# A change to a kernel

A Trainium2 kernel in raw Bass. Each change is traced through the code before it is run; then its result is given, and at the end why.

## The inputs

From the reference program:

~~~python
D_MODEL = 1024
BATCH = 1
SEQ = 1024
DEPTH = 1
N_META = 16
BLOCK_Q = 128
HEAD_DIM = 64
N_HEADS_DIFF = 8
DIFF_V_DIM = 2 * HEAD_DIM
D_QK_DIFF = 2 * N_HEADS_DIFF * HEAD_DIM
D_DIFF = N_HEADS_DIFF * DIFF_V_DIM
N_HEADS_SB = 16
D_SB = N_HEADS_SB * HEAD_DIM
D_FF = 4 * D_MODEL
ROPE_THETA = 10000.0
EPS = 1e-6
IN_SIZES = [D_QK_DIFF, D_QK_DIFF, D_DIFF, D_SB, D_SB, D_SB, D_MODEL, D_MODEL]
D_IN = sum(IN_SIZES)
kernel_name = "hybrid_diffattn_stickbreaking_gated"
_drawn_inputs = setup_inputs
def setup_inputs(seed: int = 0) -> dict:
    key = jax.random.key(seed)
    ks = jax.random.split(key, 16)
    nrm = jax.random.normal
    f32 = jnp.float32
    return {
        "x": nrm(ks[0], (BATCH, SEQ, D_MODEL), f32),
        "meta_tokens": nrm(ks[1], (N_META, D_MODEL), f32),
        "norm_mix_g": 1.0 + 0.02 * nrm(ks[2], (DEPTH, D_MODEL), f32),
        "w_in": nrm(ks[3], (DEPTH, D_MODEL, D_IN), f32) * D_MODEL ** -0.5,
        "lambda_q1": 0.1 * nrm(ks[4], (DEPTH, HEAD_DIM), f32),
        "lambda_k1": 0.1 * nrm(ks[5], (DEPTH, HEAD_DIM), f32),
        "lambda_q2": 0.1 * nrm(ks[6], (DEPTH, HEAD_DIM), f32),
        "lambda_k2": 0.1 * nrm(ks[7], (DEPTH, HEAD_DIM), f32),
        "subln_g": 1.0 + 0.02 * nrm(ks[8], (DEPTH, DIFF_V_DIM), f32),
        "w_out_a": nrm(ks[9], (DEPTH, D_DIFF, D_MODEL), f32) * D_DIFF ** -0.5,
        "w_out_b": nrm(ks[10], (DEPTH, D_SB, D_MODEL), f32) * D_SB ** -0.5,
        "w_out": nrm(ks[11], (DEPTH, D_MODEL, D_MODEL), f32) * D_MODEL ** -0.5,
        "norm_mlp_g": 1.0 + 0.02 * nrm(ks[12], (DEPTH, D_MODEL), f32),
        "w_up": nrm(ks[13], (DEPTH, D_MODEL, D_FF), f32) * D_MODEL ** -0.5,
        "w_down": nrm(ks[14], (DEPTH, D_FF, D_MODEL), f32) * D_FF ** -0.5,
        "norm_final_g": 1.0 + 0.02 * nrm(ks[15], (D_MODEL,), f32),
    }
def setup_inputs(seed=0):
    import zlib
    import numpy as np
    out = dict(_drawn_inputs(seed))
    spreads = {}
    factors = {'norm_mix_g': 3.14,
     'lambda_k1': 4.285,
     'lambda_q2': 4.548,
     'subln_g': 18.262,
     'norm_mlp_g': 10.147,
     'norm_final_g': 22.929}
    for name, (base, spread) in spreads.items():
        noise = np.random.default_rng([zlib.crc32(name.encode()), seed]).standard_normal(out[name].shape)
        drawn = base * np.exp(spread * noise) if base else spread * noise
        out[name] = __import__('jax').numpy.asarray(drawn.astype(out[name].dtype))
    for name, factor in factors.items():
        out[name] = (out[name] * factor).astype(out[name].dtype)
    return out
~~~

## The kernel

This version passes the check below. Parts that the changes do not touch are left out, as marked.

~~~python
from contextlib import ExitStack
import math
import numpy as np
import concourse.bass as bass
from concourse import mybir
F32 = mybir.dt.float32
F32R = mybir.dt.float32r
ALU = mybir.AluOpType
ACT = mybir.ActivationFunctionType
AXX = mybir.AxisListType.X
P = 128
BANK = 512
D = 1024
KT = D // P
META = 16
SEQ = 1024
L = META + SEQ
HD = 64
# ... lines 19 to 22 left out
SCALE = 1.0 / math.sqrt(HD)
# ... lines 24 to 30 left out
QT = SEQ // P
# ... lines 32 to 44 left out
    def sb(self, name, shape, dt=F32):
        return self.ctx.enter_context(self.nc.sbuf_tensor(name, shape, dt))
# ... lines 47 to 51 left out
def stage_norm(nc, ps, x, meta, norm_g, ident, hn_hi, hn_lo):
    with Scratch(nc) as s:
# ... lines 54 to 62 left out
        inverted, scaled = s.sem("n_inverted"), s.sem("n_scaled")
# ... lines 64 to 70 left out
        with nc.Block() as block:
            @block.sync
            def _(sp):
                sp.dma_start(xt[0:META, QT, :], meta).then_inc(loaded[QT], 16)
# ... lines 75 to 81 left out
            def _(act):
                for n, t in enumerate(order):
# ... lines 84 to 87 left out
                    act.activation(sq[0:m, :], xt[0:m, t, :], ACT.Square,
                                   accum_out=ssum[0:m, t:t + 1]).then_inc(summed, 1)
# ... lines 90 to 92 left out
                for n, (kt, c0, w, tiles) in enumerate(groups):
                    act.wait_ge(turned, n + 1)
                    act.activation(hn_hi[:, kt, c0:c0 + w], ps[n % 8][:, 0:w], ACT.Copy,
                                   scale=g[:, kt:kt + 1]).then_inc(hi_done, 1)
            @block.vector
            def _(dve):
                for n, t in enumerate(order):
                    m = META if t == QT else P
                    dve.wait_ge(summed, n + 1)
                    dve.tensor_scalar(ssum[0:m, t:t + 1], ssum[0:m, t:t + 1], 1.0 / D, EPS,
                                      ALU.mult, ALU.add).then_inc(mean_eps, 1)
                    dve.wait_ge(rooted, n + 1)
                    dve.reciprocal(rstd[0:m, t:t + 1], rstd[0:m, t:t + 1]).then_inc(inverted, 1)
                    dve.wait_ge(inverted, n + 1)
                    dve.tensor_scalar(xt[0:m, t, :], xt[0:m, t, :], rstd[0:m, t:t + 1], None,
                                      ALU.mult).then_inc(scaled, 1)
                dve.wait_ge(g_loaded, 16)
                for n, (kt, c0, w, tiles) in enumerate(groups):
                    dve.wait_ge(hi_done, n + 1)
                    dve.scalar_tensor_tensor(out=hn_lo[:, kt, c0:c0 + w], in0=ps[n % 8][:, 0:w],
                                             scalar=g[:, kt:kt + 1], in1=hn_hi[:, kt, c0:c0 + w],
                                             op0=ALU.mult, op1=ALU.subtract).then_inc(lo_done, 1)
# ... lines 115 to 125 left out
def product3(pe, bank, w_hi, w_lo, x_hi, x_lo, kts, first=True, last=True):
# ... lines 127 to 131 left out
def stage_channels(nc, ps, tag, w_in, cols, chunk_lists, hn_hi, hn_lo, rope, store, gate=None):
# ... lines 133 to 136 left out
    with Scratch(nc) as s:
# ... lines 138 to 156 left out
        with nc.Block() as block:
# ... lines 158 to 234 left out
            def _(pool):
                def body(u):
                    for c, (w, t0, n) in enumerate(chunks):
                        pool.wait_ge(swapped, u * C + (c + 1))
                        pool.tensor_tensor(rot2[:, c, 0:n], swp[:, c, 0:n], sin[:, t0:t0 + n],
                                           ALU.mult).then_inc(sin_done, 1)
# ... lines 241 to 245 left out
            def _(dve):
# ... lines 247 to 250 left out
                def times_cos(u, c):
# ... lines 252 to 254 left out
                    dve.tensor_tensor(rot[:, c, 0:n], ps[c][:, 0:n], cos[:, t0:t0 + n],
                                      ALU.mult).then_inc(cos_done, 1)
# ... lines 257 to 306 left out
def stage_values(nc, ps, w_in, hn_hi, hn_lo, v_dram):
# ... lines 308 to 310 left out
    with Scratch(nc) as s:
# ... lines 312 to 320 left out
        def rows(t):
            return (0, META) if t == QT else (META + t * P, P)
# ... lines 323 to 400 left out
def score_chunks(i):
    w = META + P * (i + 1)
    return {1: [(0, w)], 2: [(0, w // 2), (w // 2, w - w // 2)], 3: K_CHUNKS}[-(-w // BANK)]
# ... lines 404 to 406 left out
CHUNKS_BEFORE = [sum(len(score_chunks(j)) for j in range(i)) for i in range(QT + 1)]
GROUPS_BEFORE = [sum(len(turn_groups(j)) for j in range(i)) for i in range(QT + 1)]
CPU = 2 * CHUNKS_BEFORE[QT]
GPH = GROUPS_BEFORE[QT]
def key_col(tile):
    return 0 if tile == 0 else META + P * (tile - 1)
def chunk_no(i, h, c):
    return 2 * CHUNKS_BEFORE[i] + h * len(score_chunks(i)) + c
# ... lines 415 to 433 left out
class UnitBuffers:
    def __init__(self, s, tag, v_parts):
# ... lines 436 to 438 left out
        self.k = [[[s.sb(f"{tag}_k{p}{h}{x}", [P, L], F32R) for x in range(2)] for h in range(2)] for p in range(2)]
# ... lines 440 to 444 left out
    def load(self, sp, u, p, q_dram, k_dram, v_dram, v_unit0):
# ... lines 446 to 448 left out
                for half in range(2):
                    sp.dma_start(words(self.k[p][h][x][half * HD:(half + 1) * HD, :]), k_dram[u, h, x]).then_inc(self.loaded[p], 16)
        for a, b, n in self.v_parts:
            sp.dma_start(words(self.v[p][0:META, 0, b:b + n]),
                         v_dram[u + v_unit0, 0:META, a:a + n]).then_inc(self.loaded[p], 16)
# ... lines 454 to 470 stand in the diff
        o_norm = s.sb("d_o_norm", [P, BANK])
        o_hi, o_lo = s.sb("d_o_hi", [P, 2, BANK], F32R), s.sb("d_o_lo", [P, 2, BANK], F32R)
        ones = s.sb("d_ones", [P, P])
        lam_in = s.sb("d_lam_in", [1, 4, HD])
        lam_t = s.sb("d_lam_t", [1, HD])
        lam_s = s.sb("d_lam_s", [1, 8])
        neg_lam = s.sb("d_neg_lam", [P, 1])
# ... lines 478 to 481 left out
        scored, copied, shifted, exped = s.sem("d_scored"), s.sem("d_copied"), s.sem("d_shifted"), s.sem("d_exped")
        inverted, coef_done, scaled, mixed = s.sem("d_inverted"), s.sem("d_coef_done"), s.sem("d_scaled"), s.sem("d_mixed")
# ... lines 484 to 488 left out
        def slot(i, j):
            chunks = [] if i is None else [(h, c) + kc for h in range(2) for c, kc in enumerate(score_chunks(i))]
            groups = [] if j is None else list(enumerate(turn_groups(j)))
            if not chunks:
                return [], [("group", g) for g in groups]
# ... lines 494 to 499 stand in the diff
            unit(0, 0, 0, True)
            unit(0, 1, 1, False)
            with eng.Fori(1, UNITS // 2) as v:
                unit(v, 0, v * 2, False)
                unit(v, 1, v * 2 + 1, False)
            flush(UNITS - 1)
        with nc.Block() as block:
# ... lines 507 to 530 left out
            def _(pe):
                def score(p, u, i, h, c, k0, n):
                    no = chunk_no(i, h, c)
                    bank = S_BANKS[no % 4]
                    pe.wait_ge(copied, u * CPU + (no + 1))
                    q = ub.q[p][h][:, i * P:(i + 1) * P]
                    last = c == len(score_chunks(i)) - 1
                    pe.matmul(bank[:, 0:n], q, ub.k[p][h][1][:, k0:k0 + n], start=True, stop=False)
                    mm = pe.matmul(bank[:, 0:n], q, ub.k[p][h][0][:, k0:k0 + n], start=False, stop=not last)
                    if last:
                        mm = pe.matmul(bank[:, n - P:n], ident_r[:, :], mask_r[:, :], start=False, stop=True)
                    mm.then_inc(scored, 1)
                def turn(u, i, n, tiles):
                    no = GROUPS_BEFORE[i] + n
                    if n == 0:
                        pe.wait_ge(mixed, u * QT + (i + 1))
# ... lines 547 to 553 stand in the diff
                    at = pair % 2
                    def tile(t):
                        if t == 0:
                            pe.wait_ge(at_lo_done, u * GPH + (2 + GROUPS_BEFORE[2 * pair + 2]))
                            pe.wait_ge(o_copied, u * 4 + (pair + 1))
                        q0 = P if t == n_t - 1 else 0
                        v_hi, v_lo = ub.v[p][:, t, 0:P], ub.v[p][:, t, P:2 * P]
                        o = PV_BANK[:, q0:2 * P]
                        pe.matmul(o, v_lo, at_hi[:, at, t, q0:2 * P], start=(t == 0), stop=False)
                        pe.matmul(o, v_hi, at_lo[:, at, t, q0:2 * P], start=False, stop=False)
                        mm = pe.matmul(o, v_hi, at_hi[:, at, t, q0:2 * P], start=False, stop=(t == n_t - 1))
                        if t == n_t - 1:
                            mm.then_inc(pv_done, 1)
                    return tile, n_t
                def sums(u, half):
# ... lines 569 to 579 stand in the diff
                        if kind == "chunk":
                            score(p, u, i, *x)
                        else:
                            turn(lu, j, *x)
                        upto = (n + 1) * n_t // len(items)
                        for t in range(done, upto):
                            tile(t)
# ... lines 587 to 599 stand in the diff
                    tile, n_t = values(u % 2, u, 3)
                    for t in range(n_t):
                        tile(t)
                    sums(u, 1)
                pe.wait_ge(prep, 5)
                run(pe, unit, flush)
# ... lines 606 to 637 stand in the diff
                    m, q0, at = len(tiles), (i % 2) * P, i // 2 % 2
                    dve.wait_ge(at_hi_done, u * GPH + (no + 1))
                    dve.tensor_tensor(at_lo[:, at, tiles[0]:tiles[0] + m, q0:q0 + P],
                                      T_BANKS[no % 2][:, 0:m * P].rearrange("p (t c) -> p t c", c=P),
                                      at_hi[:, at, tiles[0]:tiles[0] + m, q0:q0 + P],
                                      ALU.subtract).then_inc(at_lo_done, 1)
                def square(u, half):
                    dve.wait_ge(o_copied, u * 4 + (2 * half + 3))
                    dve.tensor_tensor(o_sq[:, :], o_raw[:, half * BANK:(half + 1) * BANK],
                                      o_raw[:, half * BANK:(half + 1) * BANK], ALU.mult).then_inc(squared, 1)
                def normalise(u, half):
                    dve.wait_ge(o_chain, (u * 2 + half) * 2 + 2)
                    dve.scalar_tensor_tensor(out=o_norm[:, :], in0=o_raw[:, half * BANK:(half + 1) * BANK],
                                             scalar=g8[:, 0:1], in1=o_rstd[:, :], op0=ALU.mult,
                                             op1=ALU.mult).then_inc(normed, 1)
                    dve.wait_ge(o_hi_done, u * 2 + (half + 1))
                    dve.wait_ge(o_stored[half], u * 32 + 32)
                    dve.tensor_tensor(o_lo[:, half, :], o_norm[:, :], o_hi[:, half, :], ALU.subtract).then_inc(o_lo_done, 1)
                def step(u, i, mu, m, lu, j):
                    for half, items in enumerate(slot(i, j)):
                        if m is not None:
                            invert(mu, m, half)
                        for kind, x in groups_later(items):
                            if kind == "chunk":
                                copy_scores(u, i, *x)
                            else:
                                low(lu, j, *x)
                        if i is not None:
                            shift(u, i, half)
                    if m is not None:
# ... lines 668 to 683 stand in the diff
                    normalise(u, 0)
                    square(u, 1)
                    normalise(u, 1)
                ub.zero_meta(dve, prep)
                dve.memset(ones[:, :], 1.0).then_inc(prep, 1)
                dve.memset(eps[:, :], EPS).then_inc(prep, 1)
                dve.wait_ge(small_loaded, 16 * 5)
                dve.tensor_scalar(g8[:, :], g8[:, :], 1.0 - LAM_INIT, None, ALU.mult).then_inc(prep, 1)
                for n in range(2):
                    dve.tensor_tensor(lam_in[:, 2 * n, :], lam_in[:, 2 * n, :], lam_in[:, 2 * n + 1, :],
                                      ALU.mult).then_inc(lam_ready, 1)
# ... lines 695 to 700 left out
                dve.wait_ge(lam_spread, 1)
                dve.sem_inc(copied, 4)
                dve.sem_inc(at_lo_done, 2)
                dve.sem_inc(o_lo_done, 2)
                run(dve, unit, flush)
# ... lines 706 to 715 stand in the diff
                    if n == 0 and i % 2 == 0:
                        act.wait_ge(pv_done, u * 4 + (i // 2 + 1))
                    act.wait_ge(turned, u * GPH + (no + 1))
                    act.activation(at_hi[:, at, tiles[0]:tiles[0] + m, q0:q0 + P],
                                   T_BANKS[no % 2][:, 0:m * P].rearrange("p (t c) -> p t c", c=P),
                                   ACT.Copy).then_inc(at_hi_done, 1)
                def copy_out(u, q):
                    act.wait_ge(pv_done, u * 4 + (q + 3))
                    act.wait_ge(o_lo_done, u * 2 + (q // 2 + 1))
                    act.activation(o_raw[:, q * 2 * P:(q + 1) * 2 * P], PV_BANK[:, 0:2 * P], ACT.Copy).then_inc(o_copied, 1)
                def out_rstd(u, half):
                    act.wait_ge(summed, u * 2 + (half + 1))
                    act.wait_ge(normed, u * 2 + (half + 1))
                    act.activation(o_rstd[:, :], SUM_BANK[:, :], ACT.Ln, bias=eps[:, 0:1], scale=1.0 / P).then_inc(o_chain, 1)
                    act.wait_ge(o_chain, (u * 2 + half) * 2 + 1)
                    act.activation(o_rstd[:, :], o_rstd[:, :], ACT.Exp, scale=-0.5).then_inc(o_chain, 1)
                def out_high(u, half):
                    act.wait_ge(normed, u * 2 + (half + 2))
                    act.wait_ge(o_stored[half], u * 32 + 32)
                    act.activation(o_hi[:, half, :], o_norm[:, :], ACT.Copy).then_inc(o_hi_done, 1)
                def step(eu, e, lu, j):
                    for half, items in enumerate(slot(e, j)):
                        if e is not None:
                            exp(eu, e, half)
                        for kind, x in items:
                            if kind == "group":
# ... lines 742 to 759 stand in the diff
                    out_rstd(u, 0)
                    out_high(u, 0)
                    copy_out(u, 3)
                    out_rstd(u, 1)
                    out_high(u, 1)
# ... lines 765 to 770 left out
                act.activation(lam_s[:, 2:4], lam_s[:, 0:2], ACT.Exp).then_inc(prep_exp, 1)
                for half in range(2):
                    act.sem_inc(o_stored[half], 32)
                run(act, unit, flush)
            @block.gpsimd
            def _(pool):
                pool.wait_ge(lam_ready, 6)
# ... lines 778 to 786 stand in the diff
    LAG, RING = 3, 4
    S_BANKS, T_BANKS, PV_BANKS = ps[0:4], ps[4:6], ps[6:8]
    GPU = 2 * GPH
    with Scratch(nc) as s:
        ub = UnitBuffers(s, "s", [(0, 0, 2 * P)])
        take = s.sb("s_take", [P, RING, L])
        leave = s.sb("s_leave", [P, RING, L])
        one = s.sb("s_one", [P, L])
# ... lines 795 to 809 left out
        def slot(n, j):
            chunks = [] if n is None else [("chunk", (c,) + kc) for c, kc in enumerate(score_chunks(n // 2))]
            groups = [] if j is None else [("group", x) for x in enumerate(turn_groups(j // 2))]
# ... lines 813 to 820 left out
        with nc.Block() as block:
# ... lines 822 to 842 left out
            def _(pe):
                def score(p, u, n_item, c, k0, n):
                    i, h = n_item // 2, n_item % 2
                    no = chunk_no(i, h, c)
                    bank = S_BANKS[no % 4]
                    pe.wait_ge(split, u * CPU + (no + 1))
                    q = ub.q[p][h][:, i * P:(i + 1) * P]
                    last = c == len(score_chunks(i)) - 1
                    pe.matmul(bank[:, 0:n], q, ub.k[p][h][1][:, k0:k0 + n], start=True, stop=False)
                    mm = pe.matmul(bank[:, 0:n], q, ub.k[p][h][0][:, k0:k0 + n], start=False, stop=not last)
# ... lines 853 to 855 left out
                def turn(u, n_item, g, tiles):
                    if g == 0:
                        pe.wait_ge(taken, u * ITEMS + (n_item + 1))
                    no = group_no(n_item, g)
                    pe.wait_ge(at_lo_done, u * GPU + (no + 1))
                    for x, t in enumerate(tiles):
                        mm = pe.transpose(T_BANKS[no % 2][:, x * P:(x + 1) * P],
                                          take[:, n_item % RING, key_col(t):key_col(t) + P], ident[:, :])
                    mm.then_inc(turned, 1)
                def values(p, u, s_, h):
                    last_item = 4 * s_ + 2 + h
                    pe.wait_ge(at_lo_done, u * GPU + (2 + group_no(last_item, len(turn_groups(2 * s_ + 1)) - 1) + 1))
                    pe.wait_ge(o_summed, u * 4 + (s_ + 1))
                    n_t = 2 * s_ + 3
                    for t in range(n_t):
                        q0 = P if t == n_t - 1 else 0
                        w = ub.v[p][:, t, h * P:(h + 1) * P]
                        o = PV_BANKS[h][:, q0:2 * P]
                        pe.matmul(o, w, at_lo[:, h, t, q0:2 * P], start=(t == 0), stop=False)
                        mm = pe.matmul(o, w, at_hi[:, h, t, q0:2 * P], start=False, stop=(t == n_t - 1))
                    mm.then_inc(pv_done, 1)
                def step(p, u, n, lp, lu, j):
                    for kind, x in slot(n, j):
                        if kind == "chunk":
                            score(p, u, n, *x)
                        else:
                            turn(lu, j, *x)
                    if j is not None and j % 4 == 3:
                        values(lp, lu, j // 4, 0)
                    if j is not None and j % 4 == 0 and j > 0:
                        values(lp, lu, j // 4 - 1, 1)
                def unit(v, p, u, first):
                    pe.wait_ge(ub.loaded[p], (v + 1) * (16 * ub.LOADS))
                    for n in range(ITEMS):
                        if n >= LAG:
                            step(p, u, n, p, u, n - LAG)
                            if n == LAG and not first:
                                values(1 - p, u - 1, 3, 1)
                        elif first:
                            step(p, u, n, p, u, None)
                        else:
                            step(p, u, n, 1 - p, u - 1, ITEMS - LAG + n)
                def flush(u):
                    for j in range(ITEMS - LAG, ITEMS):
                        step(0, 0, None, u % 2, u, j)
                    values(u % 2, u, 3, 1)
                run(pe, unit, flush)
            @block.scalar
            def _(act):
                def sigmoids(u, n_item, c, k0, n):
                    i, h = n_item // 2, n_item % 2
                    no = chunk_no(i, h, c)
                    act.wait_ge(scored, u * CPU + (no + 1))
                    act.activation(leave[:, n_item % RING, k0:k0 + n], S_BANKS[no % 4][:, 0:n], ACT.Sigmoid,
                                   scale=-SCALE)
                    act.activation(take[:, n_item % RING, k0:k0 + n], S_BANKS[no % 4][:, 0:n], ACT.Sigmoid,
                                   scale=SCALE).then_inc(split, 1)
                def high(u, n_item, g, tiles):
                    i, h = n_item // 2, n_item % 2
                    q0, no, m = (i % 2) * P, group_no(n_item, g), len(tiles)
                    if g == 0 and i % 2 == 0:
                        act.wait_ge(pv_done, (u * 4 + i // 2) * 2 + (h + 1))
                    act.wait_ge(turned, u * GPU + (no + 1))
                    act.activation(at_hi[:, h, tiles[0]:tiles[0] + m, q0:q0 + P],
                                   T_BANKS[no % 2][:, 0:m * P].rearrange("p (t c) -> p t c", c=P),
# ... lines 921 to 926 left out
                def out_high(u, s_):
                    act.wait_ge(o_summed, u * 4 + (s_ + 2))
                    act.wait_ge(o_stored[s_], u * 32 + 32)
                    act.activation(o_hi[:, s_, :], o_sum[:, :], ACT.Copy).then_inc(o_hi_done, 1)
                def step(u, n, lu, j):
                    for kind, x in slot(n, j):
                        if kind == "chunk":
                            sigmoids(u, n, *x)
                        else:
                            high(lu, j, *x)
                    if j is not None and j % 4 == 1 and j > 1:
                        out_low(lu, j // 4 - 1)
                    if j is not None and j % 4 == 3 and j > 3:
                        out_high(lu, j // 4 - 1)
                def unit(v, p, u, first):
                    for n in range(ITEMS):
                        step(u, n, *((u, n - LAG) if n >= LAG else (u, None) if first else (u - 1, ITEMS - LAG + n)))
                        if n == LAG + 1 and not first:
                            out_low(u - 1, 3)
                        if n == LAG + 3 and not first:
                            out_high(u - 1, 3)
                def flush(u):
                    for j in range(ITEMS - LAG, ITEMS):
                        step(u, None, u, j)
                    out_low(u, 3)
                    out_high(u, 3)
# ... lines 953 to 958 left out
            def _(dve):
                def scan(u, n_item):
                    i, h = n_item // 2, n_item % 2
                    w = META + P * (i + 1)
                    no = chunk_no(i, h, len(score_chunks(i)) - 1)
                    dve.wait_ge(split, u * CPU + (no + 5))
                    r = leave[:, n_item % RING, w - 1::-1] if w == L else leave[:, n_item % RING, 0:w][:, ::-1]
                    dve.tensor_tensor_scan(r, r, one[:, 0:w], 1.0, ALU.mult, ALU.mult).then_inc(scanned, 1)
                def low(u, n_item):
                    i, h = n_item // 2, n_item % 2
                    q0 = (i % 2) * P
                    for g, tiles in enumerate(turn_groups(i)):
                        no, m = group_no(n_item, g), len(tiles)
                        dve.wait_ge(at_hi_done, u * GPU + (no + 1))
                        dve.tensor_tensor(at_lo[:, h, tiles[0]:tiles[0] + m, q0:q0 + P],
                                          T_BANKS[no % 2][:, 0:m * P].rearrange("p (t c) -> p t c", c=P),
# ... lines 975 to 993 left out
                def unit(v, p, u, first):
                    for n in range(ITEMS):
                        if n >= LAG:
                            lagged(u, n - LAG)
                        elif not first:
                            lagged(u - 1, ITEMS - LAG + n)
                        scan(u, n)
                        if n == LAG + 1 and not first:
# ... lines 1002 to 1017 left out
            def _(pool):
                with pool.Fori(0, UNITS) as u:
                    for n in range(ITEMS):
                        w, r = META + P * (n // 2 + 1), n % RING
                        pool.wait_ge(scanned, u * ITEMS + (n + 1))
                        pool.tensor_tensor(take[:, r, 0:w - 1], take[:, r, 0:w - 1], leave[:, r, 1:w],
                                           ALU.mult).then_inc(taken, 1)
def stage_constants(nc, ident, ident_r, causal_r, strict_r):
    with Scratch(nc) as s:
        masks = s.sb("c_masks", [P, 2, P])
        zeroed, selected, done = s.sem("c_zeroed"), s.sem("c_selected"), s.sem("c_done")
        with nc.Block() as block:
            @block.gpsimd
            def _(pool):
                pool.memset(ident[:, :], 0.0).then_inc(zeroed, 1)
# ... lines 1033 to 1041 left out
            def _(dve):
                dve.wait_ge(selected, 3)
                dve.tensor_copy(ident_r[:, :], ident[:, :]).then_inc(done, 1)
# ... lines 1045 to 1047 left out
def stage_merge(nc, ps, w_out_a, w_out_b, oa_dram, ob_dram, gate_dram, m_dram):
    CH = 2
    with Scratch(nc) as s:
# ... lines 1051 to 1064 left out
        with nc.Block() as block:
# ... lines 1066 to 1119 left out
            def _(dve):
                with dve.Fori(0, KT) as u:
                    for b in range(2):
# ... lines 1123 to 1126 left out
                        if b == 0:
                            for c in range(CH):
                                dve.wait_ge(mm_done, u * 4 + (c + 5))
                                dve.tensor_tensor(part[:, c, :], ps[c][:, :], gates[0][:, c * BANK:(c + 1) * BANK],
                                                  ALU.mult).then_inc(gated, 1)
                    for c in range(CH):
                        dve.wait_ge(mm_done, u * 4 + (c + 7))
                        dve.tensor_tensor(gates[1][:, c * BANK:(c + 1) * BANK], ps[2 + c][:, :],
                                          gates[1][:, c * BANK:(c + 1) * BANK], ALU.mult).then_inc(gated, 1)
# ... lines 1136 to 1159 left out
def stage_residual(nc, ps, x, w_out, mlp_g, m_dram, ident, h2, hm_hi, hm_lo):
    with Scratch(nc) as s:
# ... lines 1162 to 1172 left out
        mean_eps, rooted, inverted = s.sem("r_mean_eps"), s.sem("r_rooted"), s.sem("r_inverted")
# ... lines 1174 to 1177 left out
        with nc.Block() as block:
# ... lines 1179 to 1196 left out
            def _(act):
                def square(t, p):
                    act.wait_ge(added, t * 2 + 2)
                    act.activation(sq[:, :], h2[:, bass.ds(t, 1), :].rearrange("p o c -> p (o c)"), ACT.Square,
                                   accum_out=ssum[:, p:p + 1]).then_inc(squared, 1)
                    act.wait_ge(mean_eps, t + 1)
                    act.activation(rstd[:, p:p + 1], ssum[:, p:p + 1], ACT.Sqrt).then_inc(rooted, 1)
                def high(t):
                    for k in range(KT):
                        if k % 4 == 0:
                            act.wait_ge(turned, t * 2 + (k // 4 + 1))
                        act.activation(hm_hi[:, k, bass.ds(t * P, P)], ps[4 + k // 4][:, (k % 4) * P:(k % 4 + 1) * P],
                                       ACT.Copy, scale=g[:, k:k + 1]).then_inc(hi_done, 1)
# ... lines 1210 to 1225 left out
            def _(dve):
# ... lines 1227 to 1231 left out
                def scale(t, p):
                    dve.wait_ge(squared, t + 1)
                    dve.tensor_scalar(ssum[:, p:p + 1], ssum[:, p:p + 1], 1.0 / D, EPS, ALU.mult, ALU.add).then_inc(mean_eps, 1)
                    dve.wait_ge(rooted, t + 1)
                    dve.reciprocal(rstd[:, p:p + 1], rstd[:, p:p + 1]).then_inc(inverted, 1)
                    dve.wait_ge(inverted, t + 1)
                    dve.tensor_scalar(y[:, p, :], h2[:, bass.ds(t, 1), :].rearrange("p o c -> p (o c)"),
                                      rstd[:, p:p + 1], None, ALU.mult).then_inc(scaled, 1)
                def low(t):
                    for k in range(KT):
                        if k % 4 == 0:
                            dve.wait_ge(hi_done, t * KT + (k + 4))
                        dve.scalar_tensor_tensor(out=hm_lo[:, k, bass.ds(t * P, P)],
                                                 in0=ps[4 + k // 4][:, (k % 4) * P:(k % 4 + 1) * P],
                                                 scalar=g[:, k:k + 1], in1=hm_hi[:, k, bass.ds(t * P, P)],
                                                 op0=ALU.mult, op1=ALU.subtract).then_inc(lo_done, 1)
# ... lines 1248 to 1297 left out
def stage_mlp(nc, ps, w_up, w_down, h2, hm_hi, hm_lo):
# ... lines 1299 to 1301 left out
    with Scratch(nc) as s:
# ... lines 1303 to 1321 left out
        with nc.Block() as block:
# ... lines 1323 to 1376 left out
            def _(dve):
# ... lines 1378 to 1385 left out
                def square(g, n):
                    dve.wait_ge(relued, g * UC + (n + 1))
                    dve.scalar_tensor_tensor(out=sq[:, n % 2, :], in0=ps[n % 4][:, :], scalar=0.0,
                                             in1=relu[:, n % 2, :], op0=ALU.max, op1=ALU.mult).then_inc(sqd, 1)
# ... lines 1390 to 1442 left out
def stage_final(nc, final_g, h2, out):
    with Scratch(nc) as s:
# ... lines 1445 to 1448 left out
        mean_eps, rooted, inverted = s.sem("z_mean_eps"), s.sem("z_rooted"), s.sem("z_inverted")
        with nc.Block() as block:
            @block.sync
            def _(sp):
                sp.dma_start(g[:, :], final_g.rearrange("(o c) -> o c", o=1).broadcast_to([P, D])).then_inc(g_loaded, 16)
# ... lines 1454 to 1458 left out
            def _(act):
                for t in range(QT):
                    if t >= 2:
                        act.wait_ge(squared, t - 1)
                    act.activation(sq[:, t % 2, :], h2[:, t, :], ACT.Square,
                                   accum_out=ssum[:, t:t + 1]).then_inc(squared, 1)
# ... lines 1465 to 1467 left out
            def _(dve):
                dve.wait_ge(g_loaded, 16)
                for t in range(QT):
                    dve.wait_ge(squared, t + 1)
                    dve.tensor_scalar(ssum[:, t:t + 1], ssum[:, t:t + 1], 1.0 / D, EPS, ALU.mult, ALU.add).then_inc(mean_eps, 1)
                    dve.wait_ge(rooted, t + 1)
                    dve.reciprocal(rstd[:, t:t + 1], rstd[:, t:t + 1]).then_inc(inverted, 1)
                    dve.wait_ge(inverted, t + 1)
                    dve.scalar_tensor_tensor(out=h2[:, t, :], in0=h2[:, t, :], scalar=rstd[:, t:t + 1], in1=g[:, :],
                                             op0=ALU.mult, op1=ALU.mult).then_inc(normed, 1)
def layer(nc, a, cos, sin, out):
    with ExitStack() as keep:
        def sb(name, shape, dt=F32):
            return keep.enter_context(nc.sbuf_tensor(name, shape, dt))
        ps = [keep.enter_context(nc.psum_tensor(f"bank{i}", [P, BANK], F32)) for i in range(8)]
        ident, ident_r = sb("ident", [P, P]), sb("ident_r", [P, P], F32R)
# ... lines 1484 to 1544 left out
~~~

## The check

Each version is built for the chip and then run in the instruction-level simulator with its race detector on. The run must end, and the outputs must be finite and agree with the reference within bounds. A version can fail by a data race, a semaphore race, a deadlock, NaN or inf, wrong values, a read of memory that it has not written, or a refusal by the build. The simulator fills memory that was never written with NaN and refuses most reads of bytes that still belong to an earlier tile.

## Change 1, to the kernel above

~~~diff
--- before.py
+++ after.py
@@ -454,17 +454,17 @@
             sp.dma_start(words(self.v[p][:, 1:KEY_TILES, b:b + n]),
                          v_dram[u + v_unit0, META:L, a:a + n].rearrange("(j p) c -> p j c", p=P)).then_inc(self.loaded[p], 16)
 def stage_diff(nc, ps, q_dram, k_dram, v_dram, o_dram, lams, subln_g, ident, ident_r, mask_r):
-    EXP_LAG, MIX_LAG, LAG, RING = 1, 2, 3, 4
+    EXP_LAG, MIX_LAG, LAG = 1, 2, 4
     S_BANKS, T_BANKS, PV_BANK, SUM_BANK = ps[0:4], ps[4:6], ps[6], ps[7]
     with Scratch(nc) as s:
         ub = UnitBuffers(s, "d", [(0, 0, HD), (3 * HD, HD, HD), (HD, P, P)])
-        probs = s.sb("d_probs", [P, RING, 2, L])
+        probs = [s.sb(f"d_probs{i}", [P, 2, META + P * (i + 1)]) for i in range(QT)]
         at_hi, at_lo = s.sb("d_at_hi", [P, 2, KEY_TILES, 2 * P], F32R), s.sb("d_at_lo", [P, 2, KEY_TILES, 2 * P], F32R)
-        mx = s.sb("d_mx", [P, RING, 2, 4])
-        neg_max = s.sb("d_neg_max", [P, RING, 2])
-        row_sum = s.sb("d_row_sum", [P, RING, 2])
-        weight = s.sb("d_weight", [P, RING, 2])
-        coef = s.sb("d_coef", [P, RING])
+        mx = s.sb("d_mx", [P, QT, 2, 4])
+        neg_max = s.sb("d_neg_max", [P, QT, 2])
+        row_sum = s.sb("d_row_sum", [P, QT, 2])
+        weight = s.sb("d_weight", [P, QT, 2])
+        coef = s.sb("d_coef", [P, QT])
         o_raw = s.sb("d_o_raw", [P, SEQ])
         o_sq = s.sb("d_o_sq", [P, BANK])
         o_rstd = s.sb("d_o_rstd", [P, BANK])
@@ -494,6 +494,8 @@
             return slot_order(chunks, groups)
         def back(u, i, lag, first):
             return (u, i - lag) if i >= lag else (u, None) if first else (u - 1, QT + i - lag)
+        def has_before(u):
+            return not (isinstance(u, int) and u == 0)
         def late(j, lag):
             return j + LAG - lag if j + LAG - lag < QT else None
         def run(eng, unit, flush):
@@ -547,7 +549,7 @@
                     pe.wait_ge(at_lo_done, u * GPH + (no + 1))
                     for x, t in enumerate(tiles):
                         mm = pe.transpose(T_BANKS[no % 2][:, x * P:(x + 1) * P],
-                                          probs[:, i % RING, 0, key_col(t):key_col(t) + P], ident[:, :])
+                                          probs[i][:, 0, key_col(t):key_col(t) + P], ident[:, :])
                     mm.then_inc(turned, 1)
                 def values(p, u, pair):
                     n_t = 2 * pair + 3
@@ -569,11 +571,11 @@
                     pe.wait_ge(squared, u * 2 + (half + 1))
                     pe.wait_ge(o_lo_done, u * 2 + (half + 2))
                     pe.matmul(SUM_BANK[:, :], ones[:, :], o_sq[:, :], start=True, stop=True).then_inc(summed, 1)
-                def step(p, u, i, lp, lu, j, before=None):
+                def step(p, u, i, lp, lu, j):
                     items = sum(slot(i, j), [])
                     tile, n_t, done = None, 0, 0
-                    if j == 0 and before:
-                        tile, n_t = values(*before, 3)
+                    if j == 0 and has_before(lu):
+                        tile, n_t = values(1 - lp, lu - 1, 3)
                     elif j is not None and j % 2 == 0 and j > 0:
                         tile, n_t = values(lp, lu, j // 2 - 1)
                     for n, (kind, x) in enumerate(items):
@@ -587,13 +589,13 @@
                         done = upto
                     if j == 7:
                         sums(lu, 0)
+                    if j == 3 and has_before(lu):
+                        sums(lu - 1, 1)
                 def unit(v, p, u, first):
                     pe.wait_ge(ub.loaded[p], (v + 1) * (16 * ub.LOADS))
                     for i in range(QT):
                         lu, j = back(u, i, LAG, first)
-                        step(p, u, i, p if i >= LAG else 1 - p, lu, j, None if first else (1 - p, u - 1))
-                        if j == 3 and not first:
-                            sums(u - 1, 1)
+                        step(p, u, i, p if i >= LAG else 1 - p, lu, j)
                 def flush(u):
                     for j in range(QT - LAG, QT):
                         step(0, 0, None, u % 2, u, j)
@@ -606,32 +608,31 @@
             @block.vector
             def _(dve):
                 def copy_scores(u, i, h, c, k0, n):
-                    r, no = i % RING, chunk_no(i, h, c)
+                    no = chunk_no(i, h, c)
                     dve.wait_ge(scored, u * CPU + (no + 1))
                     if c:
                         dve.wait_ge(copied, u * CPU + (no + 4))
-                    dve.tensor_scalar(probs[:, r, h, k0:k0 + n], S_BANKS[no % 4][:, 0:n], 1.0,
-                                      mx[:, r, h, c - 1:c] if c else None, ALU.mult, ALU.max,
-                                      accum_out=mx[:, r, h, c:c + 1]).then_inc(copied, 1)
+                    dve.tensor_scalar(probs[i][:, h, k0:k0 + n], S_BANKS[no % 4][:, 0:n], 1.0,
+                                      mx[:, i, h, c - 1:c] if c else None, ALU.mult, ALU.max,
+                                      accum_out=mx[:, i, h, c:c + 1]).then_inc(copied, 1)
                 def shift(u, i, h):
-                    r, c = i % RING, len(score_chunks(i)) - 1
+                    c = len(score_chunks(i)) - 1
                     dve.wait_ge(copied, u * CPU + (chunk_no(i, h, c) + 5))
-                    dve.tensor_scalar(neg_max[:, r, h:h + 1], mx[:, r, h, c:c + 1], -SCALE, None,
+                    dve.tensor_scalar(neg_max[:, i, h:h + 1], mx[:, i, h, c:c + 1], -SCALE, None,
                                       ALU.mult).then_inc(shifted, 1)
                 def invert(u, i, h):
-                    r = i % RING
                     dve.wait_ge(exped, (u * QT + i) * 2 + (h + 1))
-                    dve.reciprocal(weight[:, r, h:h + 1], row_sum[:, r, h:h + 1]).then_inc(inverted, 1)
+                    dve.reciprocal(weight[:, i, h:h + 1], row_sum[:, i, h:h + 1]).then_inc(inverted, 1)
                     if h:
                         dve.wait_ge(inverted, (u * QT + i) * 2 + 2)
-                        dve.tensor_scalar(coef[:, r:r + 1], weight[:, r, 1:2], neg_lam[:, 0:1], None,
+                        dve.tensor_scalar(coef[:, i:i + 1], weight[:, i, 1:2], neg_lam[:, 0:1], None,
                                           ALU.mult).then_inc(coef_done, 1)
                 def mix(u, i):
-                    r, w = i % RING, META + P * (i + 1)
+                    w = META + P * (i + 1)
                     dve.wait_ge(coef_done, u * QT + (i + 1))
                     dve.wait_ge(scaled, u * QT + (i + 1))
-                    dve.scalar_tensor_tensor(out=probs[:, r, 0, 0:w], in0=probs[:, r, 1, 0:w],
-                                             scalar=coef[:, r:r + 1], in1=probs[:, r, 0, 0:w],
+                    dve.scalar_tensor_tensor(out=probs[i][:, 0, 0:w], in0=probs[i][:, 1, 0:w],
+                                             scalar=coef[:, i:i + 1], in1=probs[i][:, 0, 0:w],
                                              op0=ALU.mult, op1=ALU.add).then_inc(mixed, 1)
                 def low(u, i, n, tiles):
                     no = GROUPS_BEFORE[i] + n
@@ -668,16 +669,17 @@
                         mix(mu, m)
                     if j == 6:
                         square(lu, 0)
+                    if j is not None and has_before(lu):
+                        if j == 0:
+                            normalise(lu - 1, 0)
+                        if j == 2:
+                            square(lu - 1, 1)
+                        if j == 4:
+                            normalise(lu - 1, 1)
                 def unit(v, p, u, first):
                     for i in range(QT):
                         lu, j = back(u, i, LAG, first)
                         step(u, i, *back(u, i, MIX_LAG, first), lu, j)
-                        if j == 2 and not first:
-                            square(u - 1, 1)
-                        if j == 0 and not first:
-                            normalise(u - 1, 0)
-                        if j == 4 and not first:
-                            normalise(u - 1, 1)
                 def flush(u):
                     for j in range(QT - LAG, QT):
                         step(u, None, u, late(j, MIX_LAG), u, j)
@@ -706,10 +708,10 @@
             @block.scalar
             def _(act):
                 def exp(u, i, h):
-                    r, w = i % RING, META + P * (i + 1)
+                    w = META + P * (i + 1)
                     act.wait_ge(shifted, (u * QT + i) * 2 + (h + 1))
-                    act.activation(probs[:, r, h, 0:w], probs[:, r, h, 0:w], ACT.Exp, bias=neg_max[:, r, h:h + 1],
-                                   scale=SCALE, accum_out=row_sum[:, r, h:h + 1]).then_inc(exped, 1)
+                    act.activation(probs[i][:, h, 0:w], probs[i][:, h, 0:w], ACT.Exp, bias=neg_max[:, i, h:h + 1],
+                                   scale=SCALE, accum_out=row_sum[:, i, h:h + 1]).then_inc(exped, 1)
                 def high(u, i, n, tiles):
                     no = GROUPS_BEFORE[i] + n
                     m, q0, at = len(tiles), (i % 2) * P, i // 2 % 2
@@ -742,18 +744,19 @@
                                 high(lu, j, *x)
                     if j is not None and j % 2 == 1 and j > 1:
                         copy_out(lu, j // 2 - 1)
+                    if j is not None and has_before(lu):
+                        if j == 0:
+                            out_rstd(lu - 1, 0)
+                            out_high(lu - 1, 0)
+                        if j == 1:
+                            copy_out(lu - 1, 3)
+                        if j == 4:
+                            out_rstd(lu - 1, 1)
+                            out_high(lu - 1, 1)
                 def unit(v, p, u, first):
                     for i in range(QT):
                         lu, j = back(u, i, LAG, first)
                         step(*back(u, i, EXP_LAG, first), lu, j)
-                        if j == 1 and not first:
-                            copy_out(u - 1, 3)
-                        if j == 0 and not first:
-                            out_rstd(u - 1, 0)
-                            out_high(u - 1, 0)
-                        if j == 4 and not first:
-                            out_rstd(u - 1, 1)
-                            out_high(u - 1, 1)
                 def flush(u):
                     for j in range(QT - LAG, QT):
                         step(u, late(j, EXP_LAG), u, j)
@@ -778,9 +781,9 @@
                 pool.partition_broadcast(neg_lam[:, :], lam_s[0:1, 5:6]).then_inc(lam_spread, 1)
                 with pool.Fori(0, UNITS) as u:
                     for i in range(QT):
-                        r, w = i % RING, META + P * (i + 1)
+                        w = META + P * (i + 1)
                         pool.wait_ge(inverted, (u * QT + i) * 2 + 1)
-                        pool.tensor_tensor(probs[:, r, 0, 0:w], probs[:, r, 0, 0:w], weight[:, r, 0:1].broadcast_to([P, w]),
+                        pool.tensor_tensor(probs[i][:, 0, 0:w], probs[i][:, 0, 0:w], weight[:, i, 0:1].broadcast_to([P, w]),
                                            ALU.mult).then_inc(scaled, 1)
 def stage_stick(nc, ps, q_dram, k_dram, v_dram, o_dram, ident, ident_r, mask_r):
     ITEMS = 2 * QT
~~~

### Trace

1. The hunks, in order.
 - Constants: `LAG` 3 to 4, and `RING` goes.
 - `probs` becomes eight tensors `d_probs{i}` of `[P, 2, META + P*(i+1)]`. `mx`, `neg_max`, `row_sum`, `weight` and `coef` grow from 4 to `QT`=8 slots.
 - `has_before(u)` is added: false only for the Python int 0.
 - PE: `turn` reads `probs[i]`. `step` loses `before`, uses `values(1 - lp, lu - 1, 3)` at j=0, and takes in `sums(lu - 1, 1)` at j=3.
 - DVE: `copy_scores`, `shift`, `invert` and `mix` index by i. `normalise`/`square` of the earlier unit move into `step`.
 - ACT: `exp` is reindexed; `out_rstd`, `out_high` and `copy_out` of the earlier unit move into `step`.
 - Pool: the scaling loop is reindexed.

2. Space. `probs` before: 4*2*1040*4 = 33280 bytes per partition. After: 8*(8*16 + 128*36) = 8*4736 = 37888, a growth of 4608. The small tiles add 128 (`mx`) + 32*3 + 16 = 240. For the stage's visible large tensors, k is 33280, `at_hi`/`at_lo` 36864, and `o_raw`, `o_sq`, `o_rstd`, `o_norm`, `o_hi`, `o_lo` together 18432. With q and v inferred at 16384 and 18432, the sum with `probs` is about 161 KB. The Trainium skill's SBUF page gives about 208 KiB usable. What `layer` keeps alive is left out, so no full total exists, but the growth is small.

3. Bounds of the smaller tensors. `turn` reads `key_col(t)` to +P. For i=0, w=144: tile 0 reads 0..128 and tile 1 reads 16..144. For i=7, w=1040, tile 8 starts at 16+896=912 and ends at 1040. A middle i=3 has w=528 and its last tile ends at 528. `score_chunks(i)` covers 0..w, so `copy_scores` writes every column of both halves before `exp`, `mix` or `turn` reads. The read ends exactly on the tensor's edge.

4. Can `copy_scores(u, i)` overwrite `probs[i]` while PE still transposes unit u-1's tile? For i=6, PE runs `turn` of (u-1,6) at slot i=2 of unit u, since `back` gives QT+2-4=6. `score(u,6,...)` stands at slot 6, later on PE. For i=1, the turn is at slot 5 of unit u-1, also earlier. DVE waits `scored >= u*CPU + (no + 1)` before writing. The skill's TensorE page states matmuls start and complete in program order, and transposes are matmuls, so that semaphore covers the old reads.

5. Other writers into a reused slot. `exp(u,i)` writes `row_sum[:, i]` after `shifted`, whose DVE producer is six slots after `invert(u-1,i)` read it. Old `neg_max[:, i]` readers on ACT are covered because `invert(u-1,i)` waited on `exped` before the new `shift`. `weight[:, i, 0:1]` is read by Pool; `mix(u-1,i)` waited `scaled` before `invert(u,i)` rewrites it. `coef` is read only by `mix` on DVE and rewritten seven or more slots later behind `scaled`-dependent work. Each reuse has a whole unit's distance plus a waited chain.

6. Does LAG=4 keep mix ahead of turn? `mix` of tile j is at slot j+2, `turn` at slot j+4, waiting `mixed >= u*QT + (j+1)`. First unit: slots 0..3 have j=None, slot 4 has j=0. DVE reaches mix 0 at slot 2. Last tile: flush j=4..7 gives `late(j, MIX_LAG)` = 6, 7, None, None; tiles 4 and 5 were mixed at slots 6 and 7. ACT's `late(4, EXP_LAG)`=7. All eight tiles are covered once.

7. Does `has_before` issue each tail exactly once? Unit 0, slot 4, j=0: lu=0, nothing. Unit 1, slots 0..3: j=4..7, lu=0, so j=4 issues no tail, correct. Unit 1, slot 4: lu=1, j=0: `normalise(0,0)`, `values(1-p,0,3)`; slot 7, j=3: `sums(0,1)`. Unit 2 (v=1), slot 0: lu = v*2-1, not an int, j=4: `normalise(lu-1,1)` with lu-1=0. The last unit: flush u=UNITS-1 with j=4 issues `normalise(u-1,1)`, `out_rstd(u-1,1)`, `out_high(u-1,1)`, then the flush's own tails. No tail is dropped or doubled. For `values`, j=0 means slot 4, so lp=p and 1-p is unit u-1's parity.

8. Counts across the tails. `copy_out(u,0)` at j=3 needs `o_lo_done` 2u+1; the start is 2, so 2u-1 normalises, through (u-1,0), done at j=0. `copy_out(u,2)` at j=7 needs 2u+2, through (u-1,1), done at j=4. `sums(u,0)` at j=7 needs 2u+2 as well. Every tail is keyed by j, so the relative order is unchanged.

9. Within a tail, can engines wait in a ring? At j=4, ACT does `out_rstd(·,1)` after PE's `sums` of j=3, one slot earlier; `out_high` waits `normed`, DVE's `normalise` waits `o_chain`, then `o_hi_done`. DVE needs no later ACT work. PE at slot 0 of the next unit only scores and turns. The ring does not close among these engines.

10. The sync queue. Its loads and stores for this stage are left out. `normalise(u-1,1)` used to fall at slot 7 of unit u; it now falls at slot 0 of unit u+1, after that unit's `copy_scores`, which needs `ub.loaded` for u+1. If sync stored half 1 of u-1 before loading u+1, the queue would block: PE waits the load, DVE waits `scored`, sync waits `o_lo_done`. The printed lines do not show that order. Values of u-1 finish at slot 4 of unit u, so a load issued on that event precedes the tail.

11. Slot pairings change: i=3 with j=7 gives 4 chunks and probably 3 groups, i=7 with j=3 gives 6 chunks. `slot_order` and `groups_later` are left out; PE, DVE and ACT take their items from `slot`, DVE alone passing them through `groups_later`, and `score` still has four banks and `turn` two.

12. Weighing. Reindexing, tails and counts close on printed lines. The riskiest new access is `copy_scores` writing `probs[i]` after the previous unit's transposes, closed by `dve.wait_ge(scored, ...)`. The leftover risk is a deadlock in the unprinted sync order. A pass is the forecast.

Verdict before the run: it passes the check (chance of passing: 73 in 100).

### Result

The version passed the check.

## Why change 1 passed

A near version deadlocked:

~~~text
DeadlockException: Deadlock detected!
simulate(): machine quiescent with 7 timeline(s) still parked — deadlock:
  Core 0: PE waits for DVE, DVE waits for ACT, ACT waits for PE.
  The program has branches, so an instruction said to be still to come may never run.
  Core 0: PE is stuck at I-3762 (EventSemaphore, just before kernel.py:562): d_at_lo_done (Sem117) is 9 and must be >= 11. DVE I-5073 (TensorTensor, kernel.py:639) would add 1, but comes 5 instructions after I-5064, where DVE is stuck; 48 more instructions would add to it.
[cut]
~~~

From that version to this one (the hunks that bear on the fault; 2 others are left out):

~~~diff
--- before.py
+++ after.py
@@ -495,4 +495,6 @@
         def back(u, i, lag, first):
             return (u, i - lag) if i >= lag else (u, None) if first else (u - 1, QT + i - lag)
+        def has_before(u):
+            return not (isinstance(u, int) and u == 0)
         def late(j, lag):
             return j + LAG - lag if j + LAG - lag < QT else None
@@ -668,14 +670,15 @@
                     if j == 6:
                         square(lu, 0)
+                    if j is not None and has_before(lu):
+                        if j == 0:
+                            normalise(lu - 1, 0)
+                        if j == 2:
+                            square(lu - 1, 1)
+                        if j == 4:
+                            normalise(lu - 1, 1)
                 def unit(v, p, u, first):
                     for i in range(QT):
                         lu, j = back(u, i, LAG, first)
                         step(u, i, *back(u, i, MIX_LAG, first), lu, j)
-                        if j == 2 and not first:
-                            square(u - 1, 1)
-                        if j == 0 and not first:
-                            normalise(u - 1, 0)
-                        if j == 4 and not first:
-                            normalise(u - 1, 1)
                 def flush(u):
                     for j in range(QT - LAG, QT):
@@ -742,16 +745,17 @@
                     if j is not None and j % 2 == 1 and j > 1:
                         copy_out(lu, j // 2 - 1)
+                    if j is not None and has_before(lu):
+                        if j == 0:
+                            out_rstd(lu - 1, 0)
+                            out_high(lu - 1, 0)
+                        if j == 1:
+                            copy_out(lu - 1, 3)
+                        if j == 4:
+                            out_rstd(lu - 1, 1)
+                            out_high(lu - 1, 1)
                 def unit(v, p, u, first):
                     for i in range(QT):
                         lu, j = back(u, i, LAG, first)
                         step(*back(u, i, EXP_LAG, first), lu, j)
-                        if j == 1 and not first:
-                            copy_out(u - 1, 3)
-                        if j == 0 and not first:
-                            out_rstd(u - 1, 0)
-                            out_high(u - 1, 0)
-                        if j == 4 and not first:
-                            out_rstd(u - 1, 1)
-                            out_high(u - 1, 1)
                 def flush(u):
                     for j in range(QT - LAG, QT):
~~~

The place most likely to break is a tail at `j == 4`. With `LAG` 4, `back` gives j = 4 at slot 0 of the next unit, where `lu` is already `u - 1`. With `LAG` 3 it gave j = 4 at slot 7 with `lu` equal to `u`, so the old `u - 1` was right there.

The near version kept `if j == 4 and not first:` with `out_rstd(u - 1, 1)` and `normalise(u - 1, 1)`. At slot 0 of unit 1 that asks for unit 0's second half. `out_rstd(0, 1)` waits `summed` >= 2, but PE issues `sums(0, 0)` only at slot 3 of unit 1 and `sums(0, 1)` at slot 7. The message's ring fits: PE waits for DVE's `d_at_lo_done`, DVE likely waits in `normalise` for `o_chain`, and ACT likely waits for `summed`. The message prints PE's semaphore only; the DVE and ACT waits are inferred.

This version keys the tails to `lu - 1` under `if j is not None and has_before(lu):`. At that slot `lu` is 0, so nothing is issued. The first `j == 4` tail comes at slot 0 of unit 2 and the last in `flush`, each after `sums(lu - 1, 1)` at j = 3. The rule comes from the code and the message: an in-order queue must not wait for work that another queue reaches only after work still behind that wait.

On a chip. No chip run of this version is shown, and a pass in the simulator leaves that open.

The trace in hindsight. The forecast was right. Step 7 decided it: at unit 1, slot 0, j = 4 it finds no tail because `lu` is 0; step 9 adds that `sums` precedes the j = 4 tail.

Step 9 is false in "PE at slot 0 of the next unit only scores and turns": j = 4 is even and above 0, so PE also runs `values(lp, lu, 1)`. Its waits are for the lows of tiles 0 to 3 and an `o_copied` count, fed by earlier steps, so the conclusion stands.

Step 10 rested on the unprinted sync queue and step 11 on the unprinted `slot_order` and `groups_later`; the simulator pass settles both for this build. Step 2 inferred the q and v sizes; the build accepted the space. Step 12 named the `copy_scores` reuse as riskiest, not the tails.

To carry over. When a pipeline lag changes, recompute for each tail keyed by j which unit `lu` names at that slot, and check that the work it waits for is issued earlier on the other engines' queues.
